# Final PEER value product: tail and late expert blocks moved to the split float32r path, with the g_final load and the miss fallback rescheduled

A Trainium2 kernel in Tile, reviewed for correctness before it was run.

## The reference

~~~python
import jax, jax.numpy as jnp
from jax import lax
import numpy as np
D_MODEL = 2048
BATCH = 1
SEQ = 256
DEPTH = 1
CHUNK = 64
Q_BLOCK = 128
D_CONV = D_MODEL // 2
CONV_GROUPS = 8
CONV_K = 3
QK_NOPE = 128
QK_ROPE = 64
V_HEAD = 128
MLA_HEADS = (D_MODEL // 2) // V_HEAD
D_ATTN_OUT = MLA_HEADS * V_HEAD
Q_LORA = D_MODEL // 4
KV_LORA = D_MODEL // 4
ROPE_THETA = 10000.0
D_MIX = D_CONV + D_ATTN_OUT
IN_SPLIT_SIZES = (D_CONV, D_CONV, D_CONV, Q_LORA, KV_LORA, QK_ROPE)
IN_COLS = sum(IN_SPLIT_SIZES)
PEER_HEADS = 8
PEER_N_KEYS = 128
PEER_N_EXPERTS = PEER_N_KEYS * PEER_N_KEYS
PEER_QDIM = 256
PEER_TOPK = 16
PEER_TOKEN_BLOCK = 128
N_MOD = 6
EPS = 1e-6
NEG_INF = -1e30
kernel_name = 'hybrid_conv_mla_peer_adaln_block'
def rms_norm(x, g):
    x32 = x.astype(jnp.float32)
    y = x32 * lax.rsqrt(jnp.mean(x32 * x32, axis=-1, keepdims=True) + EPS)
    return (y * g.astype(jnp.float32)).astype(x.dtype)
def group_rms_norm(x, g, n_groups):
    shp = x.shape
    xg = x.reshape(shp[:-1] + (n_groups, shp[-1] // n_groups)).astype(jnp.float32)
    y = xg * lax.rsqrt(jnp.mean(xg * xg, axis=-1, keepdims=True) + EPS)
    return (y.reshape(shp) * g.astype(jnp.float32)).astype(x.dtype)
def rope_tables(seq, dim):
    inv = 1.0 / (ROPE_THETA ** (jnp.arange(0, dim, 2, dtype=jnp.float32) / dim))
    ang = jnp.arange(seq, dtype=jnp.float32)[:, None] * inv[None, :]
    return jnp.cos(ang), jnp.sin(ang)
def apply_rope(x, cos, sin):
    x32 = x.astype(jnp.float32)
    x1, x2 = jnp.split(x32, 2, axis=-1)
    out = jnp.concatenate([x1 * cos - x2 * sin, x2 * cos + x1 * sin], axis=-1)
    return out.astype(x.dtype)
def short_conv_mixer(b_gate, c_gate, h, conv_w):
    z = c_gate * h
    seq = z.shape[1]
    zp = jnp.pad(z, ((0, 0), (CONV_K - 1, 0), (0, 0)))
    y = conv_w[0] * zp[:, 0:seq]
    for k in range(1, CONV_K):
        y = y + conv_w[k] * zp[:, k:k + seq]
    return b_gate * y
def mla_attention(q_lat, kv_lat, k_rope_raw, g_q_lat, w_uq, g_kv_lat, w_ukv):
    bsz, seq, _ = q_lat.shape
    q = (rms_norm(q_lat, g_q_lat) @ w_uq).reshape(bsz, seq, MLA_HEADS, QK_NOPE + QK_ROPE)
    q_nope, q_rope = q[..., :QK_NOPE], q[..., QK_NOPE:]
    kv = (rms_norm(kv_lat, g_kv_lat) @ w_ukv).reshape(bsz, seq, MLA_HEADS, QK_NOPE + V_HEAD)
    k_nope, v = kv[..., :QK_NOPE], kv[..., QK_NOPE:]
    cos, sin = rope_tables(seq, QK_ROPE)
    q_rope = apply_rope(q_rope, cos[None, :, None, :], sin[None, :, None, :])
    k_rope = apply_rope(k_rope_raw, cos[None], sin[None])
    scale = (QK_NOPE + QK_ROPE) ** -0.5
    chunk_id = jnp.arange(seq) // CHUNK
    outs = []
    for blk in range(seq // Q_BLOCK):
        q0, q1 = blk * Q_BLOCK, (blk + 1) * Q_BLOCK
        s = (jnp.einsum('bqhd,bkhd->bhqk', q_nope[:, q0:q1], k_nope[:, :q1])
             + jnp.einsum('bqhr,bkr->bhqk', q_rope[:, q0:q1], k_rope[:, :q1])).astype(jnp.float32) * scale
        mask = chunk_id[None, :q1] <= chunk_id[q0:q1, None]
        s = jnp.where(mask, s, NEG_INF)
        p = jax.nn.softmax(s, axis=-1).astype(v.dtype)
        outs.append(jnp.einsum('bhqk,bkhd->bqhd', p, v[:, :q1]))
    o = jnp.concatenate(outs, axis=1)
    return o.reshape(bsz, seq, D_ATTN_OUT)
def peer_ffn(h, w_q, sub_keys, u_tab, v_tab):
    bsz, seq, d = h.shape
    q = (h @ w_q).reshape(bsz, seq, PEER_HEADS, 2, PEER_QDIM // 2)
    scores = jnp.einsum('bshpd,hpnd->bshpn', q, sub_keys).astype(jnp.float32)
    top_v, top_i = lax.top_k(scores, PEER_TOPK)
    cand = top_v[..., 0, :, None] + top_v[..., 1, None, :]
    cand = cand.reshape(bsz, seq, PEER_HEADS, PEER_TOPK * PEER_TOPK)
    best_v, best_i = lax.top_k(cand, PEER_TOPK)
    i1 = jnp.take_along_axis(top_i[..., 0, :], best_i // PEER_TOPK, axis=-1)
    i2 = jnp.take_along_axis(top_i[..., 1, :], best_i % PEER_TOPK, axis=-1)
    expert = i1 * PEER_N_KEYS + i2
    gate = jax.nn.softmax(best_v, axis=-1).astype(h.dtype)
    n_sel = PEER_HEADS * PEER_TOPK
    n_blk = (bsz * seq) // PEER_TOKEN_BLOCK
    hb = h.reshape(n_blk, PEER_TOKEN_BLOCK, d)
    eb = expert.reshape(n_blk, PEER_TOKEN_BLOCK, n_sel)
    gb = gate.reshape(n_blk, PEER_TOKEN_BLOCK, n_sel)
    def token_block(args):
        hx, ids, g = args
        u = u_tab[ids]
        a = jnp.einsum('td,tnd->tn', hx, u)
        act = jax.nn.gelu(a, approximate=False) * g
        return jnp.einsum('tn,tnd->td', act, v_tab[ids])
    out = lax.map(token_block, (hb, eb, gb))
    return out.reshape(bsz, seq, d)
def setup_inputs(seed: int = 0) -> dict:
    key = jax.random.key(seed)
    ks = jax.random.split(key, 20)
    f32 = jnp.float32
    nrm = lambda k, shape, s: jax.random.normal(k, shape, f32) * s
    gain = lambda k, shape: 1.0 + 0.02 * jax.random.normal(k, shape, f32)
    L = DEPTH
    return {
        'x': jax.random.normal(ks[0], (BATCH, SEQ, D_MODEL), f32),
        'c': jax.random.normal(ks[1], (BATCH, D_MODEL), f32),
        'w_ada': nrm(ks[2], (L, D_MODEL, N_MOD * D_MODEL), 0.5 * D_MODEL ** -0.5),
        'b_ada': nrm(ks[3], (L, N_MOD * D_MODEL), 0.02),
        'g_norm_mix': gain(ks[4], (L, D_MODEL)),
        'w_in': nrm(ks[5], (L, D_MODEL, IN_COLS), D_MODEL ** -0.5),
        'conv_w': nrm(ks[6], (L, CONV_K, D_CONV), CONV_K ** -0.5),
        'g_q_lat': gain(ks[7], (L, Q_LORA)),
        'w_uq': nrm(ks[8], (L, Q_LORA, MLA_HEADS * (QK_NOPE + QK_ROPE)), Q_LORA ** -0.5),
        'g_kv_lat': gain(ks[9], (L, KV_LORA)),
        'w_ukv': nrm(ks[10], (L, KV_LORA, MLA_HEADS * (QK_NOPE + V_HEAD)), KV_LORA ** -0.5),
        'g_out_conv': gain(ks[11], (L, D_CONV)),
        'g_out_attn': gain(ks[12], (L, D_ATTN_OUT)),
        'w_out': nrm(ks[13], (L, D_MIX, D_MODEL), D_MIX ** -0.5),
        'g_norm_ffn': gain(ks[14], (L, D_MODEL)),
        'peer_w_q': nrm(ks[15], (L, D_MODEL, PEER_HEADS * PEER_QDIM), D_MODEL ** -0.5),
        'peer_sub_keys': nrm(ks[16], (L, PEER_HEADS, 2, PEER_N_KEYS, PEER_QDIM // 2), (PEER_QDIM // 2) ** -0.5),
        'peer_u': nrm(ks[17], (L, PEER_N_EXPERTS, D_MODEL), D_MODEL ** -0.5),
        'peer_v': nrm(ks[18], (L, PEER_N_EXPERTS, D_MODEL), PEER_HEADS ** -0.5),
        'g_final': gain(ks[19], (D_MODEL,)),
    }
def reference(x, c, w_ada, b_ada, g_norm_mix, w_in, conv_w, g_q_lat, w_uq, g_kv_lat, w_ukv,
              g_out_conv, g_out_attn, w_out, g_norm_ffn, peer_w_q, peer_sub_keys, peer_u, peer_v, g_final):
    split_at = np.cumsum(IN_SPLIT_SIZES)[:-1].tolist()
    c_act = jax.nn.silu(c)
    for l in range(DEPTH):
        mod = c_act @ w_ada[l] + b_ada[l]
        sh_m, sc_m, gt_m, sh_f, sc_f, gt_f = [m[:, None, :] for m in jnp.split(mod, N_MOD, axis=-1)]
        h = rms_norm(x, g_norm_mix[l]) * (1 + sc_m) + sh_m
        proj = h @ w_in[l]
        b_g, c_g, h_c, q_lat, kv_lat, k_rope_raw = jnp.split(proj, split_at, axis=-1)
        conv_out = short_conv_mixer(b_g, c_g, h_c, conv_w[l])
        attn_out = mla_attention(q_lat, kv_lat, k_rope_raw, g_q_lat[l], w_uq[l],
                                 g_kv_lat[l], w_ukv[l])
        merged = jnp.concatenate([group_rms_norm(conv_out, g_out_conv[l], CONV_GROUPS),
                                  group_rms_norm(attn_out, g_out_attn[l], MLA_HEADS)], axis=-1)
        x = x + gt_m * (merged @ w_out[l])
        h2 = rms_norm(x, g_norm_ffn[l]) * (1 + sc_f) + sh_f
        x = x + gt_f * peer_ffn(h2, peer_w_q[l], peer_sub_keys[l], peer_u[l], peer_v[l])
    return rms_norm(x, g_final)
_drawn_inputs = setup_inputs
def setup_inputs(seed=0):
    import zlib
    import numpy as np
    out = dict(_drawn_inputs(seed))
    spreads = {}
    factors = {'g_norm_mix': 6.227,
     'g_q_lat': 8.0,
     'g_kv_lat': 8.0,
     'g_out_conv': 53.746,
     'g_out_attn': 21.419,
     'g_norm_ffn': 24.758,
     'g_final': 24.733}
    for name, (base, spread) in spreads.items():
        noise = np.random.default_rng([zlib.crc32(name.encode()), seed]).standard_normal(out[name].shape)
        drawn = base * np.exp(spread * noise) if base else spread * noise
        out[name] = __import__('jax').numpy.asarray(drawn.astype(out[name].dtype))
    for name, factor in factors.items():
        out[name] = (out[name] * factor).astype(out[name].dtype)
    return out
~~~

## The kernel before

This version passed the check below.

Parts that the change does not touch are left out, as marked.

~~~python
from contextlib import ExitStack
import numpy as np
import concourse.bass as bass
import concourse.tile as tile
from concourse import mybir
from concourse._compat import with_exitstack
F32 = mybir.dt.float32
F32R = mybir.dt.float32r
BF = mybir.dt.bfloat16
U32 = mybir.dt.uint32
I32 = mybir.dt.int32
AF = mybir.ActivationFunctionType
ALU = mybir.AluOpType
AX = mybir.AxisListType
PSUM = bass.MemoryType.PSUM
DRAM = bass.MemoryType.DRAM
D = 2048
T = 256
NC_ = D // 128
EPS = 1e-6
NEG = -1e30
HEADS = 8
PHEADS = 8
TOPK = 16
NBLK = 128
UPART = 48
ABUFS = 7
E2BUFS = 4
HOLD = 2
WRAW = 4
ARBUFS = 0
S2BUFS = 6
SIDE = 3.3
HPP = 60
HPU = 100
CLASSES = ((3, 0, 2), (51, 0, 10), (243, 7, 14), (48, 12, 15), (240, 13, 22), (252, 20, 27), (255, 25, 30),
# ... lines 37 to 39 left out
NSORT = max(hi for _, _, hi in CLASSES)
ORDER = (79, 96, 0, 58, 101, 60, 48, 25, 67, 86, 68, 57, 63, 92, 64, 29, 6, 98, 12, 10, 24, 49, 55, 34, 11, 9, 43,
# ... lines 42 to 44 left out
SORT_FROM = 51
SORT_SIDE = 2.4
TAIL = 2
EARLY = 7
HELD = 5
AHEAD = 8
EARLY_AT = NBLK - 10
RAWS = 11
LATE = 4
ADA_STEPS = (3, 3, 2)
ADA_LAST = (0, 1, 1)
PACE = (48 - sum(ADA_LAST)) / 43.0
ADA_PE = (4, 5, 6, 7, 12, 13, 14, 15)
ABLK = 8
TB = 16
VEC = {}
_off = 0
for _n, _w in (("c", 16), ("b_ada", 80), ("g_norm_mix", 16), ("g_norm_ffn", 16), ("conv_w", 24),
               ("g_q_lat", 4), ("g_kv_lat", 4), ("g_out_conv", 8), ("g_out_attn", 8)):
    VEC[_n] = _off
    _off += _w
NVEC = _off
def plan():
    need = [0] * NSORT
    for m, lo, hi in CLASSES:
        for b in range(lo, hi):
            need[b] |= m
    late = [b for b in range(NSORT) if need[b] == 15][-2:] + [b for b in range(NSORT) if need[b] == 240][-LATE:]
    assert sorted(ORDER + tuple(late)) == list(range(NSORT))
    turns, pairs, singles = [], [[], []], [[] for _ in range(4)]
    def emit(kind, lanes):
        turns.append([(x.pop(0)[0:2] + (kind,)) for x in lanes if x])
    for n, b in enumerate(ORDER):
        for tt in range(2):
            half = need[b] >> 4 * tt & 15
            if half == 15:
                turns.append([(n, tt, "full")])
                continue
            for q in (2 * tt, 2 * tt + 1):
                x = need[b] >> 2 * q & 3
                if x == 3:
                    pairs[q % 2].append((n, q))
                else:
                    for g in (2 * q, 2 * q + 1):
                        if need[b] >> g & 1:
                            singles[g % 4].append((n, g))
        last = n == len(ORDER) - 1
        for kind, lanes in (("pair", pairs), ("single", singles)):
            while all(lanes) or any(x and (last or x[0][0] <= n - HELD) for x in lanes):
                emit(kind, lanes)
    for n, b in enumerate(late):
        turns.append([(len(ORDER) + n, need[b] // 240, "late")])
    return ORDER + tuple(late), turns
class Halves:
    def __init__(self, parts):
        self.parts = parts
    def __getitem__(self, key):
        return self.parts[key[1] // 8][:, key[1] % 8]
def AGENDA(attend, conv_norm):
    return {
        3: [lambda: attend(0, 0)],
        5: [lambda: attend(1, 0)],
        7: [lambda: attend(1, 2)],
        9: [lambda: attend(0, 4)],
        11: [lambda: attend(1, 4)],
        13: [lambda: attend(1, 6)],
        15: [lambda: conv_norm(0, 4, "cn0")],
        17: [lambda: conv_norm(4, 2, "cn1")],
    }
@with_exitstack
def hybrid_block_kernel(
    ctx: ExitStack,
    tc: tile.TileContext,
# ... lines 118 to 130 left out
    b_gtf: bass.AP,
    g_final: bass.AP,
    c_rope: bass.AP,
    c_mask: bass.AP,
    c_mats: bass.AP,
    out: bass.AP,
):
    nc = tc.nc
    V, S, PE = nc.vector, nc.scalar, nc.tensor
    cst = ctx.enter_context(tc.tile_pool(name="cst", bufs=1))
    wp = ctx.enter_context(tc.tile_pool(name="wp", bufs=2))
    psp = ctx.enter_context(tc.tile_pool(name="psp", bufs=8, space=PSUM))
    drp = ctx.enter_context(tc.tile_pool(name="drp", bufs=1, space=DRAM))
    gd = drp.tile([T // TB, 128, 128, TB], F32, name="gd")
    xd = drp.tile([2, 128, 2048], F32, name="xd")
    actd = drp.tile([NBLK * 128, T], F32, name="actd")
    def ps_tile(name):
        return psp.tile([128, 512], F32, tag="ps", name=name)
    ident = cst.tile([128, 128], F32, name="ident")
    ones = cst.tile([128, 128], F32, name="ones")
    V.memset(ones, 1.0)
    iota = cst.tile([128, 128], F32, name="iota")
    nc.gpsimd.iota(iota, pattern=[[1, 128]], base=0, channel_multiplier=0,
                   allow_small_or_imprecise_dtypes=True)
    pidx = cst.tile([128, 1], F32, name="pidx")
    nc.gpsimd.iota(pidx, pattern=[[0, 1]], base=0, channel_multiplier=1,
                   allow_small_or_imprecise_dtypes=True)
    modc = cst.tile([128, 5, 16], F32, name="modc")
    cact = cst.tile([128, 16], F32, name="cact")
# ... lines 160 to 162 left out
    def load_raw(src, name):
        raw = wp.tile([128, 2048], F32, tag="wraw", name=name, bufs=WRAW)
        nc.sync.dma_start(raw, src)
        return raw
    def load_split(src, name, hp=HPP, alloc=None):
        raw = load_raw(src, "r" + name)
        with tc.high_priority(offset=hp):
            if alloc is not None:
                hi, lo = alloc("h" + name), alloc("l" + name)
            else:
                hi = wp.tile([128, 2048], F32R, tag="whi", name="h" + name)
                lo = wp.tile([128, 2048], F32R, tag="wlo", name="l" + name)
            S.activation(hi, raw, AF.Copy)
            V.tensor_tensor(lo, raw, hi.bitcast(F32), ALU.subtract)
        return hi, lo
    def split_to(src, hi, lo):
        S.activation(hi, src, AF.Copy)
        V.tensor_tensor(lo, src, hi.bitcast(F32), ALU.subtract)
    def mm3(dst, w, rhs, ncx, woff=0, sets=None):
        whi, wlo = w
        rhi, rlo = rhs
        sets = sets or (tuple(range(ncx)),)
        for cs in sets:
            for c in cs:
                sl = slice((woff + c) * 128, (woff + c + 1) * 128)
                PE.matmul(dst, lhsT=whi[:, sl], rhs=rhi[:, c], start=(c == sets[0][0]), stop=False)
                PE.matmul(dst, lhsT=whi[:, sl], rhs=rlo[:, c], start=False, stop=False)
            for c in cs:
                sl = slice((woff + c) * 128, (woff + c + 1) * 128)
                PE.matmul(dst, lhsT=wlo[:, sl], rhs=rhi[:, c], start=False, stop=(c == sets[-1][-1]))
    def rstd_of(pool, tag, ss, n, shape, name, bufs):
        def mk(k):
            return pool.tile(shape, F32, tag=tag, name=f"{name}{k}", bufs=bufs)
# ... lines 196 to 204 left out
    def ada_acc(acc, m, k, pool=None):
        if pool is None:
            raw = load_raw(w_ada[m - 2, k], f"ada{m}_{k}")
        else:
            raw = pool.tile([128, 2048], F32, tag="ar", name=f"ada{m}_{k}", bufs=ARBUFS)
            nc.sync.dma_start(raw, w_ada[m - 2, k])
        if k == 0:
            V.tensor_scalar(acc, raw, cact[:, 0:1], None, ALU.mult)
        else:
            V.scalar_tensor_tensor(acc, raw, cact[:, k:k + 1], acc, ALU.mult, ALU.add)
    with tc.tile_pool(name="pre", bufs=1) as pre:
        def s2(name):
            return pre.tile([128, 512], F32, tag="s2", name=name, bufs=S2BUFS)
        def t8(name, dt=F32, shape=(128, 8, 256)):
            return pre.tile(list(shape), dt, tag="t8", name=name, bufs=6)
        vec = pre.tile([128, NVEC], F32, name="vec")
        nc.sync.dma_start(vec, vecs)
        nc.sync.dma_start(ident, c_mats[:, 0])
        perm = pre.tile([128, 128], F32, name="perm")
        zsel = pre.tile([128, 31], F32, name="zsel")
        V.memset(zsel, 0.0)
        V.memset(zsel[:, 15:16], 1.0)
        quad = pre.tile([128, 1], F32, name="quad")
# ... lines 228 to 233 left out
        xt = pre.tile([128, 16, 256], F32, name="xt")
        for i in range(2):
            nc.sync.dma_start(xt[:, 8 * i:8 * i + 8], xT[:, 8 * i:8 * i + 8])
        rope_t = pre.tile([128, 2, 256], F32, name="rope_t")
        mask_t = pre.tile([128, 2, 512], F32, name="mask_t")
# ... lines 239 to 244 left out
        def spawn(gen):
            pending.append(gen)
            step(gen)
        def step(gen):
            if next(gen, StopIteration) is StopIteration:
                pending.remove(gen)
        def tick():
            for gen in list(pending):
                step(gen)
        def drain():
# ... lines 255 to 266 left out
        def ada_cols(m, c0, src):
# ... lines 268 to 271 left out
            if m in (1, 4):
                g = VEC["g_norm_mix" if m == 1 else "g_norm_ffn"] + c0
                V.scalar_tensor_tensor(dst, dst, 1.0, vec[:, g:g + n], ALU.add, ALU.mult)
        def ada_stream(ms):
            for m in ms:
                acc = t8(f"acc{m}", shape=(128, 2048))
# ... lines 278 to 282 left out
        def small(name, n):
            return pre.tile([128, n], F32, tag="sm", name=name, bufs=6)
# ... lines 285 to 304 left out
        def big(tag, name, dt=F32R, shape=(128, 16, 256)):
            return cst.tile(list(shape), dt, tag=tag, name=name)
        def shift_split(src, shift, hi, lo):
            S.activation(hi, src, AF.Identity, bias=shift)
            V.scalar_tensor_tensor(lo, src, shift, hi.bitcast(F32), ALU.add, ALU.subtract)
# ... lines 310 to 320 left out
        r0 = pre.tile([128, 256], F32, name="r0")
# ... lines 322 to 375 left out
        krT = pre.tile([128, 256], F32, name="krT")
        kr2 = pre.tile([128, 2, 256], F32, name="kr2")
        V.memset(kr2, 0.0)
        qrT = pre.tile([128, 4, 256], F32, name="qrT")
# ... lines 380 to 502 left out
        ATT_SCALE = float(192 ** -0.5)
        def attend(qt, h0):
            nk = qt + 1
            kv = 128 * nk
            G = 4 // nk
# ... lines 508 to 518 left out
            st = pre.tile([128, 3, 4], F32, tag="st", name=nm + "st", bufs=3)
            sv = s.rearrange("p (g k) -> p g k", g=G)
            V.tensor_reduce(st[:, 0, :G], sv, AX.X, ALU.max, negate=True)
            for g in range(G):
                S.activation(sv[:, g], sv[:, g], AF.Exp, bias=st[:, 0, g:g + 1],
# ... lines 524 to 580 left out
        for q in range(4):
            nxt = ada_q(q + 1) if q < 3 else ada
            ws0 = {}
            for g in range(NG0):
                for gg_ in range(g, min(NG0, g + (2 if q == 3 else 1))):
                    if gg_ not in ws0:
                        ws0[gg_] = load_split(w_in0[gg_, q], f"win0_{gg_}_{q}")
                whi, wlo = ws0[g]
                if g == 0:
                    for j in range(4):
                        c = 4 * q + j
                        shift_split(xsv[q][j // 2][:, j % 2], modc[:, 0, c:c + 1], h[0][:, c], h[1][:, c])
                for n in range(4):
                    dst = pin[2 * g + n // 2][:, (n % 2) * 256:(n % 2) * 256 + 256]
                    for j in range(4):
                        c = 4 * q + j
                        sl = slice((4 * n + j) * 128, (4 * n + j + 1) * 128)
                        PE.matmul(dst, lhsT=whi[:, sl], rhs=h[0][:, c],
                                  start=(c == 0 and n % 2 == 0), stop=False, skip_group_check=True)
                        PE.matmul(dst, lhsT=whi[:, sl], rhs=h[1][:, c], start=False, stop=False,
                                  skip_group_check=True)
                    for j in range(4):
                        c = 4 * q + j
                        sl = slice((4 * n + j) * 128, (4 * n + j + 1) * 128)
                        PE.matmul(dst, lhsT=wlo[:, sl], rhs=h[0][:, c], start=False, stop=(c == 15),
                                  skip_group_check=True)
                if q == 3:
                    after_in0(g)
                for _ in range((ADA_STEPS if q < 3 else ADA_LAST)[g]):
                    next(nxt, None)
            if q == 0:
                nc.sync.dma_start(perm, c_mats[:, 1])
                nc.sync.dma_start(rope_t, c_rope)
                nc.sync.dma_start(mask_t, c_mask)
        conv_group(0, [pin_nt(9 + i) for i in range(3)])
        conv_group(1)
# ... lines 617 to 619 left out
        vt = pre.tile([128, 2, 1024], F32, tag="t8", name="vt", bufs=6)
# ... lines 621 to 647 left out
        for k in range(2):
            for c in sets[k]:
                sl = slice(c * 128, (c + 1) * 128)
                for dt in range(2):
                    for i in range(2):
                        PE.matmul(pw[dt][:, :256], lhsT=ws[dt][0][:, sl], rhs=mgs[c // 8][i][:, c % 8],
                                  start=(k == 0 and c == sets[0][0] and i == 0), stop=False)
            if k == 0:
                tick()
            for dt in range(2):
                for c in sets[k]:
                    PE.matmul(pw[dt][:, :256], lhsT=ws[dt][1][:, c * 128:(c + 1) * 128], rhs=mgs[c // 8][0][:, c % 8],
                              start=False, stop=(k == 1 and c == sets[1][-1]))
            if k == 0:
                drain()
# ... lines 663 to 675 left out
        h2 = big("T1", "h2hi"), Halves([big(t, "h2lo" + t, F32R, (128, 8, 256)) for t in ("T3a", "T3b")])
        pss1 = ps_tile("x1ss")
        ss_cols(pss1, sacc1, 0)
        rb1 = rstd_bc(rstd_cols(pss1, 2, D, "n1"), (0, 1), "n1b")
        for c in range(0, 16, 2):
            xv = xs1[:, c:c + 2]
            V.tensor_tensor(xv, xv, rb1[:, :256].unsqueeze(1).to_broadcast([128, 2, 256]), ALU.mult)
            for j in range(2):
                shift_split(xv[:, j], modc[:, 3, c + j:c + j + 1], h2[0][:, c + j], h2[1][:, c + j])
        for tt in range(2):
            x1 = t8(f"x1_{tt}", shape=(128, 2048))
            for d4 in range(4):
                p = ps_tile(f"x1p{tt}_{d4}")
                for j in range(4):
                    PE.transpose(p[:, j * 128:(j + 1) * 128],
                                 xt[:, 4 * d4 + j, tt * 128:(tt + 1) * 128], ident)
                S.activation(x1[:, d4 * 512:(d4 + 1) * 512], p, AF.Copy)
            S.dma_start(xd[tt], x1)
    ap_ = ctx.enter_context(tc.tile_pool(name="ap", bufs=1))
    gp = ctx.enter_context(tc.tile_pool(name="gp", bufs=2))
    sp = ctx.enter_context(tc.tile_pool(name="sp", bufs=1))
    def load_tile(name):
        return wp.tile([128, 2048], F32, tag="whi", name=name)
    def a8(name, shape=(128, 8, 256), dt=F32):
        return ap_.tile(list(shape), dt, tag="A", name=name, bufs=ABUFS)
    def g8(name, shape, dt=F32):
        return gp.tile(list(shape), dt, tag="G", name=name)
    keyT = a8("keyT", (128, 16, 128))
    S.dma_start(keyT, keys)
    qT = [a8(f"qT{i}") for i in range(2)]
    sc = [a8(f"sc{i}", (128, 16, 128)) for i in range(2)]
    tks = a8("tks", (128, 2048))
    svs = [tks[:, i * 256:(i + 1) * 256].rearrange("p (h k) -> p h k", k=16) for i in range(2)]
    sis = [tks[:, 512 + i * 256:768 + i * 256].bitcast(U32).rearrange("p (h k) -> p h k", k=16)
           for i in range(2)]
    sifs = [tks[:, 1024 + i * 256:1280 + i * 256].rearrange("p (h k) -> p h k", k=16) for i in range(2)]
    def m1(name, dt=F32):
        return sp.tile([128, 256], dt, tag="m1", name=name, bufs=5)
    def e2(name):
        return sp.tile([128, 512], F32, tag="e2", name=name, bufs=E2BUFS)
    def top16(dv, di, s_, tmp):
        V.max(dv[:, 0:8], s_)
        V.max_index(di[:, 0:8], dv[:, 0:8], s_)
        V.match_replace(tmp, dv[:, 0:8], s_, -3.0e38)
        V.max(dv[:, 8:16], tmp)
        V.max_index(di[:, 8:16], dv[:, 8:16], tmp)
    def key_scores(q4):
        for tt in range(2):
            ps = ps_tile(f"psc{q4}_{tt}")
            for j in range(4):
                hp = 4 * q4 + j
                PE.matmul(ps[:, j * 128:(j + 1) * 128],
                          lhsT=qT[hp // 8][:, hp % 8, tt * 128:(tt + 1) * 128], rhs=keyT[:, hp],
                          start=True, stop=True)
            S.activation(sc[tt][:, 4 * q4:4 * q4 + 4].rearrange("p a b -> p (a b)"), ps, AF.Copy)
    def key_topk(q4):
# ... lines 732 to 734 left out
    for nt in range(16):
# ... lines 736 to 738 left out
        S.activation(qT[nt // 8][:, nt % 8], p[:, :256], AF.Copy)
        if nt % 4 == 0 and nt:
            key_scores(nt // 4 - 1)
        if nt % 4 == 1 and nt > 1:
            key_topk(nt // 4 - 1)
    i1T, i2T, gT = [m1(n) for n in ("i1T", "i2T", "gT")]
    work = cst.tile([128, 4096], F32, tag="T2", name="work")
    picked = work[:, 0:1024].rearrange("p (g i) -> p g i", g=8)
    stages = {}
    def oh_make(tt, q):
        t = tt * 128 + q * 4
        it = iota.unsqueeze(1).to_broadcast([128, 4, 128])
        ohs = []
        for i, src in enumerate((i2T, i1T)):
            oh = e2(f"oh{tt}_{q}") if i else work[:, 2048 + 512 * ((32 * tt + q) % 3):][:, :512]
            oh = oh.rearrange("p (t i) -> p t i", t=4)
            V.tensor_tensor(oh, it, src[:, t:t + 4].unsqueeze(2).to_broadcast([128, 4, 128]), ALU.is_equal)
            ohs.append(oh)
        for j in range(4):
            S.activation(ohs[1][:, j], ohs[1][:, j], AF.Copy, scale=gT[:, t + j:t + j + 1])
        return ohs
    def oh_use(tt, q, ohs):
# ... lines 761 to 765 left out
        for j in range(4):
            keep(PE.matmul(p[:, j * 128:(j + 1) * 128], lhsT=ohs[0][:, j], rhs=ohs[1][:, j],
                          start=True, stop=True))
        S.activation(stage[:, :, qq * 4:(qq + 1) * 4].rearrange("p i t -> p t i"),
                     p.rearrange("p (t i) -> p t i", t=4), AF.Copy)
        if qq == TB // 4 - 1:
            S.dma_start(gd[tt * (128 // TB) + tb], stage)
            gm = picked[:, 4 * tt + tb * TB // 32]
            if tb * TB % 32 == 0:
                V.tensor_reduce(gm, stage, AX.X, ALU.max)
            else:
                mx = e2(f"mx{tt}_{tb}")[:, :128]
                V.tensor_reduce(mx, stage, AX.X, ALU.max)
                V.tensor_tensor(gm, gm, mx, ALU.max)
    def side_steps():
        key_scores(3)
# ... lines 782 to 785 left out
        for tt in range(2):
            V.tensor_copy(sifs[tt], sis[tt])
            tk = sp.tile([128, 2048], F32, tag="tk", name=f"tk{tt}")
# ... lines 789 to 833 left out
            for q in range(32):
                ohs = oh_make(tt, q)
                held.append((tt, q, ohs))
                if len(held) > HOLD:
                    oh_use(*held.pop(0))
                yield 1.2
# ... lines 840 to 851 left out
    def gtf_finish(acc):
        bt = g8("bt", (128, 2048))
        nc.gpsimd.dma_start(bt, b_gtf.partition_broadcast(128))
        for j in range(4):
            p = ps_tile(f"gtfp{j}")
            sl = slice(j * 512, (j + 1) * 512)
            PE.matmul(p, lhsT=ones, rhs=acc[:, sl], start=True, stop=True)
            V.tensor_tensor(acc[:, sl], p, bt[:, sl], ALU.add)
    perm = cst.tile([128, 128], U32, name="perm_idx")
    miss = cst.tile([128, 1], I32, name="miss")
    def sort_steps():
        nk = len(CLASSES) + 1
        cls = work[:, 2048:2048 + 64 * nk].bitcast(BF).rearrange("p (k i) -> p k i", k=nk)
        flat = sp.tile([128, 512], BF, tag="m1", name="tri", bufs=5)
# ... lines 866 to 868 left out
        lims = work[:, 1408:1408 + 2 * nk]
        nc.sync.dma_start(lims, c_mats[:, 2, 0:2 * nk])
        V.tensor_single_scalar(work[:, 0:1024], work[:, 0:1024], 0.0, ALU.is_gt)
        V.memset(picked[:, :, NBLK - TAIL:], 0.0)
        quart = e2("quart").rearrange("p (q i) -> p q i", q=4)
        pp = picked.rearrange("p (q s) i -> p q s i", s=2)
        V.tensor_tensor(quart, pp[:, :, 0], pp[:, :, 1], ALU.max)
        yield 3.0
        keys = [work[:, 1536 + 128 * i:1664 + 128 * i] for i in range(2)]
# ... lines 878 to 913 left out
        most = work[:, 1728:1729]
        V.tensor_reduce(most, over, AX.X, ALU.max)
        V.tensor_single_scalar(most, most, 0.0, ALU.is_gt)
        V.tensor_copy(miss, most)
# ... lines 918 to 931 left out
        for k4 in range(0, nk, 4):
            pr = ps_tile(f"rank{k4}")
            keep(PE.matmul(pr, lhsT=tri, rhs=cls[:, k4:k4 + 4].rearrange("p k i -> p (k i)"), start=True, stop=False,
                          skip_group_check=True))
            for k in range(4):
                keep(PE.matmul(pr[:, k * 128:(k + 1) * 128], lhsT=tot[:, k4 + k:k4 + k + 1].to_broadcast([128, 128]),
                              rhs=tri, start=False, stop=(k == 3), skip_group_check=True))
            yield 2.6
            if waiting is not None:
                collect(*waiting)
            waiting = (k4, pr)
# ... lines 943 to 954 left out
        it = iota.unsqueeze(1).to_broadcast([128, 4, 128])
        late = None
        def invert(ch, oh, vals):
            for i in range(4):
                keep(PE.matmul(pi[:, :256], lhsT=oh[:, 0, i], rhs=vals[:, i].rearrange("p a b -> p (a b)"),
                              start=(ch == 0 and i == 0), stop=(ch == 31 and i == 3)))
        for ch in range(32):
            isl = slice(ch * 4, (ch + 1) * 4)
            oh = sp.tile([128, 2, 4, 128], BF, tag="e2", name=f"sl{ch}", bufs=E2BUFS)
            vals = sp.tile([128, 4, 2, 128], BF, tag="e2", name=f"sv{ch}", bufs=E2BUFS)
# ... lines 965 to 968 left out
            V.tensor_tensor(vals[:, :, 1], oh[:, 1], iota[:, isl].unsqueeze(2).to_broadcast([128, 4, 128]),
                            ALU.mult)
            if late is not None:
                invert(*late)
            late = (ch, oh, vals)
            yield 2.4
        yield 2.4
        invert(*late)
        yield 6.0
        pf = work[:, 1280:1408]
# ... lines 979 to 984 left out
    def pay(x):
        nonlocal budget
        budget += x
        while budget > 0:
            st = next(side, None)
            if st is None:
                break
            budget -= st
    ab = []
    ggs = {}
    def ask(k):
        gg = ggs[k] = g8(f"gg{k}", (128, T // TB, ABLK, TB))
        keep(nc.gpsimd.dma_start(gg, gd[:, :, k * ABLK:(k + 1) * ABLK, :].rearrange("tb p i t -> p tb i t")))
    def weigh(k, n=ABLK):
        gg = ggs.pop(k)
        av = ab[k].rearrange("p i (a t) -> p i a t", t=TB)
        gv = gg.rearrange("p a i t -> p i a t")
        keep(V.tensor_tensor(av[:, :n], av[:, :n], gv[:, :n], ALU.mult))
        put(k, n)
        return av, gv
    def put(k, n):
        keep(nc.gpsimd.dma_start(actd[k * ABLK * 128:(k * ABLK + n) * 128].rearrange("(i p) t -> p i t", p=128),
                                ab[k][:, :n]))
    zero = e2("zero")
    V.memset(zero, 0.0)
    S.dma_start(actd[(NBLK - TAIL) * 128:].rearrange("(i p) t -> p i t", p=128),
                zero.rearrange("p (i t) -> p i t", i=TAIL))
    NG = NBLK // ABLK
    asks, weighs = {}, {}
    for k in range(NG):
        at = max(UPART + 3 + k * (NBLK - TAIL - 3 - UPART) // NG, min(8 * k + 9, NBLK - TAIL - 1))
        asks.setdefault(at - 3, []).append(k)
        if k < NG - 1:
            weighs.setdefault(at, []).append(k)
    v_rows = peer_v.rearrange("b p d -> (b p) d")
    main, turns = plan()
    raws, ms = [], []
    until = [max(i for i, p in enumerate(turns) if any(x[0] == n for x in p)) for n in range(len(main))]
    early = []
    def index(b):
        return bass.IndirectOffsetOnAxis(ap=perm[:, b:b + 1], axis=0)
    def fetch_raw(n):
        if EARLY - 2 <= n < EARLY:
            if not early:
                early.append(cst.tile([128, 2, 2048], F32, tag="T2", name="early"))
            raw = early[0][:, n - EARLY + 2]
        elif n >= EARLY and (n - EARLY) % RAWS in (0, 1, 4, 5):
            raw = wp.tile([128, 2048], F32, tag="wraw", name=f"rv{n}", bufs=WRAW)
        else:
            raw = a8(f"rv{n}", (128, 2048))
        raws.append(raw)
        keep(nc.gpsimd.indirect_dma_start(raw, None, v_rows, index(main[n])))
    def fetch_m(n):
        if n % 16 == 0:
            ms.append(g8(f"mc{n}", (128, 8, 256)))
        elif n % 8 == 0:
            ms.append(cst.tile([128, 8, 256], F32, tag="T3a" if n % 32 == 8 else "T3b", name=f"mc{n}"))
        keep(nc.gpsimd.indirect_dma_start(ms[-1][:, n % 8], None, actd[:, :], index(main[n])))
    for i1 in range(NBLK):
        if i1 % ABLK == 0:
            ab.append(a8(f"A{i1}"))
        w = load_split(peer_u[i1], f"u{i1}", HPU)
        p = ps_tile(f"pu{i1}")
        mm3(p[:, :256], w, h2, 16)
        S.activation(ab[-1][:, i1 % ABLK], p[:, :256], AF.Gelu)
        if i1 < UPART:
            pay(SIDE)
            continue
        if i1 == UPART:
            for _ in side:
                pass
            gtf = sp.tile([128, 2048], F32, tag="tk", name="gtf")
# ... lines 1057 to 1063 left out
        if i1 == EARLY_AT:
            for _ in side:
                pass
            for n in range(EARLY):
                fetch_raw(n)
        if i1 == NBLK - TAIL - 1:
            last = weigh(NG - 1, ABLK - TAIL)
        if i1 >= NBLK - TAIL:
            r = i1 % ABLK
            keep(V.tensor_tensor(last[0][:, r], last[0][:, r], last[1][:, r], ALU.mult))
        if i1 >= SORT_FROM:
            pay(SORT_SIDE)
        if i1 % 2 == 0:
            next(gts, None)
        if i1 == NBLK - 10:
            for _ in gts:
                pass
            gtf_finish(gtf)
    for _ in side:
        pass
    po = [ps_tile(f"po{i}") for i in range(8)]
    SIZE = {"full": 128, "late": 128, "pair": 64, "single": 32}
    def product(raw, m, at, kind, d4, start=False, stop=False):
        size = SIZE[kind]
        tt, row = at * size // 128, at * size % 128
        keep(PE.matmul(po[tt * 4 + d4][row:row + size], lhsT=m[:, at * size:(at + 1) * size],
                       rhs=raw[:, d4 * 512:(d4 + 1) * 512], start=start, stop=stop, skip_group_check=True,
                       tile_position=None if size == 128 else (0, row)))
    def product3(parts, tt):
        hi, lo, m = parts
        for mi, r in ((0, hi), (0, lo), (1, hi)):
            for d4 in range(4):
                keep(PE.matmul(po[tt * 4 + d4], lhsT=m[:, mi, tt * 128:(tt + 1) * 128],
                               rhs=r[:, d4 * 512:(d4 + 1) * 512], start=False, stop=False, skip_group_check=True))
    for n in range(EARLY):
        fetch_m(n)
    tails = [load_raw(peer_v[NBLK - TAIL + i], f"rvd{i}") for i in range(TAIL)]
    for i in range(TAIL):
        for tt in range(2):
            for d4 in range(4):
                product(tails[i], ab[-1][:, ABLK - TAIL + i], tt, "late", d4, start=(i == 0))
    asked = EARLY
    oacc = None
    fulls = [n for n in range(len(main)) if any((n, tt, "full") in p for p in turns for tt in range(2))]
    parts = {}
    third = []
    def prepare(k):
        n = fulls[k]
        if k % 3 < 2:
            hi = wp.tile([128, 2048], F32R, tag="whi", name=f"hv{n}")
            lo = wp.tile([128, 2048], F32R, tag="wlo", name=f"lv{n}")
        else:
            if not third:
                third.append(cst.tile([128, 2, 2048], F32R, tag="T1", name="third"))
            hi, lo = third[0][:, 0], third[0][:, 1]
        m = sp.tile([128, 2, 256], F32R, tag="e2", name=f"mv{n}", bufs=E2BUFS)
        split_to(raws[n], hi, lo)
        split_to(ms[n // 8][:, n % 8], m[:, 0], m[:, 1])
        parts[n] = hi, lo, m
    end_of = {tt: max(i for i, p in enumerate(turns) for n, at, k in p if at * SIZE[k] // 128 == tt) for tt in range(2)}
    at_if = next(i for i, p in enumerate(turns) if max(x[0] for x in p) + AHEAD >= len(main) - 1)
    at_late = next(i for i, p in enumerate(turns) if p[0][2] == "late")
    rest = []
    for b in range(NBLK):
        have = {at * SIZE[k] // 32 + j for n, at, k in sum(turns, []) if main[n] == b for j in range(SIZE[k] // 32)}
        rest.append((b, [g for g in range(8) if g not in have]))
    def home_free(n, i):
        if n < EARLY:
            return True
        before = n - RAWS
        if before < EARLY:
            before = {13: 0, 14: 1, 15: 2, 16: 3, 17: 4}.get(n, -1)
        return before < 0 or until[before] < i
    i = 0
    while i < len(turns):
        group = turns[i:i + 1] if i < len(turns) - 2 else turns[i:]
        now = max(x[0] for p in group for x in p)
        while asked < len(main) and asked <= now + AHEAD and home_free(asked, i):
            fetch_raw(asked)
            fetch_m(asked)
            asked += 1
        assert asked > now
        done = sum(until[n] < i for n in fulls)
        while len(parts) < min(len(fulls), done + 3) and fulls[len(parts)] < asked:
            prepare(len(parts))
        if group[0][0][2] == "full":
            n, tt, _ = group[0][0]
            product3(parts[n], tt)
        else:
            for d4 in range(4):
                for k, p in enumerate(group):
                    for n, at, kind in p:
                        product(raws[n], ms[n // 8][:, n % 8], at, kind, d4,
                                stop=end_of[at * SIZE[kind] // 128] == i + k)
        if oacc is None and all(until[n] <= i for n in range(EARLY - 2, EARLY)):
            oacc = cst.tile([128, 2, 2048], F32, tag="T2", name="oacc")
            for tt in range(2):
                nc.sync.dma_start(oacc[:, tt], xd[tt])
        if i == at_if:
            flag = nc.values_load(miss[0:1, 0:1], min_val=0, max_val=1)
            xr = g8("xr", (128, 2048))
            with tc.If(flag > 0):
                xm = e2("xm")
                for rb, gs in rest:
                    if gs:
                        nc.gpsimd.indirect_dma_start(xr, None, v_rows, index(rb))
                        nc.gpsimd.indirect_dma_start(xm[:, :256], None, actd[:, :], index(rb))
                        for g in gs:
                            for d4 in range(4):
                                product(xr, xm[:, :256], g, "single", d4)
        if i == at_late:
            gfin = load_tile("gfin")
            nc.sync.dma_start(gfin, g_final.partition_broadcast(128))
        i += len(group)
    def add_up(po, j, tt, name):
        ds_ = slice(j * 512, (j + 1) * 512)
        tmp = e2(name)
        V.tensor_tensor(tmp, po[tt * 4 + j], gtf[:, ds_], ALU.mult)
        V.tensor_tensor(oacc[:, tt, ds_], oacc[:, tt, ds_], tmp, ALU.add)
    for tt in range(2):
        fs = sp.tile([128, 4], F32, tag="fs", name=f"fs{tt}", bufs=2)
        for d4 in range(4):
            add_up(po, d4, tt, f"ev{tt}_{d4}")
            S.activation(po[tt * 4 + d4], oacc[:, tt, d4 * 512:(d4 + 1) * 512], AF.Square, accum_out=fs[:, d4:d4 + 1])
        fsum = sp.tile([128, 1], F32, tag="fsum", name=f"fsum{tt}", bufs=2)
        V.tensor_reduce(fsum, fs, AX.X, ALU.add)
        r = rstd_of(sp, "frs", fsum, D, [128, 1], f"fr{tt}", 4)
        for d4 in range(4):
            ds_ = slice(d4 * 512, (d4 + 1) * 512)
            V.tensor_tensor(oacc[:, tt, ds_], oacc[:, tt, ds_], gfin[:, ds_], ALU.mult)
        for hf in range(2):
            hs = slice(hf * 1024, (hf + 1) * 1024)
            if hf:
                S.activation(oacc[:, tt, hs], oacc[:, tt, hs], AF.Copy, scale=r)
            else:
                V.tensor_scalar(oacc[:, tt, hs], oacc[:, tt, hs], r, None, ALU.mult)
            (S if hf else nc.sync).dma_start(out[tt * 128:(tt + 1) * 128, hs], oacc[:, tt, hs])
def _col(a):
    a = np.asarray(a).reshape(-1, 128)
# ... lines 1203 to 1207 left out
def _consts():
# ... lines 1209 to 1213 left out
    rope[:, 0] = np.tile(cos, (4, 1))
# ... lines 1215 to 1219 left out
    mask[:, 0] = np.tile(m0, (1, 4))
    mask[:, 1] = np.tile(m1, (1, 2))
    mats = np.zeros((128, 3, 128), f)
    lims = [128 * lo for _, lo, _ in CLASSES] + [-1] + [128 * hi for _, _, hi in CLASSES] + [1 << 15]
    mats[:, 2, :len(lims)] = np.array(lims)
    mats[:, 0] = np.eye(128, dtype=f)
    pm = np.zeros((128, 128), f)
# ... lines 1227 to 1230 left out
def kernel(**inputs):
# ... lines 1232 to 1265 left out
    named = [("xT", xT), ("vecs", vecs), ("w_ada", w_ada), ("w_ada01", ada01), ("w_in", w_in), ("w_in0", w_in0), ("w_uq", uq), ("w_ukv", ukv),
             ("w_out", w_out), ("w_q", w_q), ("keys", keys), ("peer_u", pu), ("peer_v", pv),
             ("b_gtf", a["b_ada"][0][5 * D:]), ("g_final", a["g_final"]),
             ("c_rope", rope), ("c_mask", mask), ("c_mats", mats)]
    nc = _bacc.Bacc("TRN2", target_bir_lowering=False, num_devices=1)
    arrays, args = {}, []
    for name, arr in named:
        arr = np.ascontiguousarray(arr)
        arrays[f"in_{name}_dram"] = arr
        args.append(nc.dram_tensor(f"in_{name}_dram", arr.shape, _mybir.dt.from_np(arr.dtype),
                                   kind="ExternalInput").ap())
    args.append(nc.dram_tensor("out_0_dram", (T, D), _mybir.dt.from_np(np.dtype("float32")),
# ... lines 1278 to 1283 left out
~~~

## The change

The change runs the two unsorted tail blocks and the six held-back "late" blocks through the three-term float32r product (`product3`) that the other full blocks already use, in place of plain fp32 matmuls. The tails become entries -2 and -1 of `fulls`, are split by `prepare` before the first `fetch_m` gathers, and open the eight `po` accumulators. `g_final` moves to an "A" slot, since the "whi" slots now hold split operands until the end. It is loaded, together with the fallback test, as soon as every gather has been asked for.

~~~diff
--- before.py
+++ after.py
@@ -63,8 +63,9 @@
                ("g_q_lat", 4), ("g_kv_lat", 4), ("g_out_conv", 8), ("g_out_attn", 8)):
     VEC[_n] = _off
     _off += _w
 NVEC = _off
+SIZE = {"full": 128, "pair": 64, "single": 32}
 def plan():
     need = [0] * NSORT
     for m, lo, hi in CLASSES:
         for b in range(lo, hi):
@@ -92,9 +93,9 @@
         for kind, lanes in (("pair", pairs), ("single", singles)):
             while all(lanes) or any(x and (last or x[0][0] <= n - HELD) for x in lanes):
                 emit(kind, lanes)
     for n, b in enumerate(late):
-        turns.append([(len(ORDER) + n, need[b] // 240, "late")])
+        turns.append([(len(ORDER) + n, need[b] // 240, "full")])
     return ORDER + tuple(late), turns
 class Halves:
     def __init__(self, parts):
         self.parts = parts
@@ -693,10 +694,8 @@
             S.dma_start(xd[tt], x1)
     ap_ = ctx.enter_context(tc.tile_pool(name="ap", bufs=1))
     gp = ctx.enter_context(tc.tile_pool(name="gp", bufs=2))
     sp = ctx.enter_context(tc.tile_pool(name="sp", bufs=1))
-    def load_tile(name):
-        return wp.tile([128, 2048], F32, tag="whi", name=name)
     def a8(name, shape=(128, 8, 256), dt=F32):
         return ap_.tile(list(shape), dt, tag="A", name=name, bufs=ABUFS)
     def g8(name, shape, dt=F32):
         return gp.tile(list(shape), dt, tag="G", name=name)
@@ -1081,31 +1080,25 @@
             gtf_finish(gtf)
     for _ in side:
         pass
     po = [ps_tile(f"po{i}") for i in range(8)]
-    SIZE = {"full": 128, "late": 128, "pair": 64, "single": 32}
     def product(raw, m, at, kind, d4, start=False, stop=False):
         size = SIZE[kind]
         tt, row = at * size // 128, at * size % 128
         keep(PE.matmul(po[tt * 4 + d4][row:row + size], lhsT=m[:, at * size:(at + 1) * size],
                        rhs=raw[:, d4 * 512:(d4 + 1) * 512], start=start, stop=stop, skip_group_check=True,
                        tile_position=None if size == 128 else (0, row)))
-    def product3(parts, tt):
+    def product3(parts, tt, start, stop):
         hi, lo, m = parts
-        for mi, r in ((0, hi), (0, lo), (1, hi)):
+        for t, (mi, r) in enumerate(((0, hi), (0, lo), (1, hi))):
             for d4 in range(4):
                 keep(PE.matmul(po[tt * 4 + d4], lhsT=m[:, mi, tt * 128:(tt + 1) * 128],
-                               rhs=r[:, d4 * 512:(d4 + 1) * 512], start=False, stop=False, skip_group_check=True))
-    for n in range(EARLY):
-        fetch_m(n)
+                               rhs=r[:, d4 * 512:(d4 + 1) * 512], start=start and t == 0, stop=stop and t == 2,
+                               skip_group_check=True))
     tails = [load_raw(peer_v[NBLK - TAIL + i], f"rvd{i}") for i in range(TAIL)]
-    for i in range(TAIL):
-        for tt in range(2):
-            for d4 in range(4):
-                product(tails[i], ab[-1][:, ABLK - TAIL + i], tt, "late", d4, start=(i == 0))
-    asked = EARLY
     oacc = None
-    fulls = [n for n in range(len(main)) if any((n, tt, "full") in p for p in turns for tt in range(2))]
+    fulls = list(range(-TAIL, 0)) + [n for n in range(len(main))
+                                     if any((n, tt, "full") in p for p in turns for tt in range(2))]
     parts = {}
     third = []
     def prepare(k):
         n = fulls[k]
@@ -1116,14 +1109,21 @@
             if not third:
                 third.append(cst.tile([128, 2, 2048], F32R, tag="T1", name="third"))
             hi, lo = third[0][:, 0], third[0][:, 1]
         m = sp.tile([128, 2, 256], F32R, tag="e2", name=f"mv{n}", bufs=E2BUFS)
-        split_to(raws[n], hi, lo)
-        split_to(ms[n // 8][:, n % 8], m[:, 0], m[:, 1])
+        split_to(raws[n] if n >= 0 else tails[n], hi, lo)
+        split_to(ms[n // 8][:, n % 8] if n >= 0 else ab[-1][:, ABLK + n], m[:, 0], m[:, 1])
         parts[n] = hi, lo, m
+    for k in range(TAIL):
+        prepare(k)
+    for n in range(EARLY):
+        fetch_m(n)
+    asked = EARLY
+    for n in range(-TAIL, 0):
+        for tt in range(2):
+            product3(parts[n], tt, n == -TAIL, False)
     end_of = {tt: max(i for i, p in enumerate(turns) for n, at, k in p if at * SIZE[k] // 128 == tt) for tt in range(2)}
-    at_if = next(i for i, p in enumerate(turns) if max(x[0] for x in p) + AHEAD >= len(main) - 1)
-    at_late = next(i for i, p in enumerate(turns) if p[0][2] == "late")
+    gfin = None
     rest = []
     for b in range(NBLK):
         have = {at * SIZE[k] // 32 + j for n, at, k in sum(turns, []) if main[n] == b for j in range(SIZE[k] // 32)}
         rest.append((b, [g for g in range(8) if g not in have]))
@@ -1142,14 +1142,14 @@
             fetch_raw(asked)
             fetch_m(asked)
             asked += 1
         assert asked > now
-        done = sum(until[n] < i for n in fulls)
+        done = sum(n < 0 or until[n] < i for n in fulls)
         while len(parts) < min(len(fulls), done + 3) and fulls[len(parts)] < asked:
             prepare(len(parts))
         if group[0][0][2] == "full":
             n, tt, _ = group[0][0]
-            product3(parts[n], tt)
+            product3(parts[n], tt, False, end_of[tt] == i)
         else:
             for d4 in range(4):
                 for k, p in enumerate(group):
                     for n, at, kind in p:
@@ -1158,9 +1158,11 @@
         if oacc is None and all(until[n] <= i for n in range(EARLY - 2, EARLY)):
             oacc = cst.tile([128, 2, 2048], F32, tag="T2", name="oacc")
             for tt in range(2):
                 nc.sync.dma_start(oacc[:, tt], xd[tt])
-        if i == at_if:
+        if gfin is None and asked == len(main):
+            gfin = a8("gfin", (128, 2048))
+            nc.sync.dma_start(gfin, g_final.partition_broadcast(128))
             flag = nc.values_load(miss[0:1, 0:1], min_val=0, max_val=1)
             xr = g8("xr", (128, 2048))
             with tc.If(flag > 0):
                 xm = e2("xm")
@@ -1170,11 +1172,8 @@
                         nc.gpsimd.indirect_dma_start(xm[:, :256], None, actd[:, :], index(rb))
                         for g in gs:
                             for d4 in range(4):
                                 product(xr, xm[:, :256], g, "single", d4)
-        if i == at_late:
-            gfin = load_tile("gfin")
-            nc.sync.dma_start(gfin, g_final.partition_broadcast(128))
         i += len(group)
     def add_up(po, j, tt, name):
         ds_ = slice(j * 512, (j + 1) * 512)
         tmp = e2(name)
~~~

## The check

The check is the build for the chip, then a run in the instruction-level simulator with its race detector on. The run must end, and the outputs must be finite and agree with the reference within bounds. The ways it can end:

A. it passes
B. a data race: two accesses to the same memory (SBUF, PSUM or DRAM) that nothing orders, a PSUM bank conflict among them
C. a semaphore race: a wait that different increments can meet, or an increment or clear that is not ordered with a wait and can change what the wait sees
D. deadlock or hang: instructions wait on each other for ever, whether the build finds the cycle, the simulator stops, or the run times out
E. NaN or inf turns up in an output or on the way
F. wrong values: finite, but they differ from the reference by more than the check allows
G. a read of memory that was never written or still holds another tile's data, or an access out of bounds
H. the build refuses the kernel: no space, an operand or instruction that the hardware rules do not allow, or a check of the builder such as low-precision accumulation
I. the chip stops the program with an error

## The review, before the run

**Consumption of the turn list (least trusted).** The loop still forms `group = turns[i:i + 1] if i < len(turns) - 2 else turns[i:]`, so the last trip takes two turns. Formerly both had kind "late" and went to the `else` branch, which walks `for k, p in enumerate(group)`. `plan()` now labels them "full", so the trip enters `if group[0][0][2] == "full"`.

That branch reads only `n, tt, _ = group[0][0]` and calls `product3` once. Then `i += len(group)` adds 2 and the loop ends.

With L turns, `late` holds two blocks of need 15 followed by four of need 240:
- Turns L-6 and L-5 belong to tt 0, and L-4 to L-1 belong to tt 1.
- At i = L-2 the block `len(main) - 2` is multiplied.
- Turn L-1, block `len(main) - 1` on tokens 128..255, is never multiplied. It is fetched and can be split, but no matmul reads it.

The fallback does not restore it. `rest` builds `have` from all of `turns`, so that block counts as covered, and the `If` runs only when `miss` is set.

The stop flag shows the same mismatch. `end_of[1]` is L-1, but i never takes that value, so `stop=end_of[tt] == i` is never true for tt 1. The Trainium skill's PSUM page measures `last_mm` as having no effect, and these matmuls pass `skip_group_check=True`. The lost stop alone should therefore be harmless.

**Size of the error.** A need-240 block is a packed run of 128 sorted experts used by tokens 128..255. Class 240 spans both upper quarters, so a full block of it loses at least 256 token-expert terms. `g_norm_ffn` is scaled by about 25, which makes the gates peaked and the PEER term large beside x. Several tokens lose a dominant expert, giving finite errors far above rounding.

**Accumulator opening: safe.** The first product is `product3(parts[-2], tt, True, False)`. It starts only on t == 0, on all 128 rows of each of four banks per tt. Later terms accumulate.

**Tail operands: safe.** `tails[-2]`, `tails[-1]` and `ab[-1][:, ABLK + n]` resolve to slices 6 and 7, the blocks weighed at the end. Shapes match `m[:, 0]`, and the split is the one already used for other full blocks.

**whi/wlo/T1 slots: safe.** `done` counts the two negatives at once, so k runs to at most done + 2. k = 3 and 4 reuse the slots of k = 0 and 1, whose products already stand earlier in program order. `third` takes T1 after the last `mm3` has read h2hi.

**e2: safe.** At most three live `mv` tiles plus `xm` fill the 4 buffers.

**A and wraw slots: safe for the gathers.** ab14, rv0..rv4 and ab15 are seven A tiles, and ab15 is now freed by the splits. rv11 and rv12 reuse the tails' wraw slots. `home_free` is unchanged.

**gfin in "A": doubtful.** It is the eighth claimant and is asked for before the `If`, when some of the last eleven raws may be unread. `home_free` proves only that block `len(main) - 12` is finished. The load sits on SP, nothing inside the `If` reads it, and no later gather needs an A slot. It can wait until a raw is released. A cycle would need the scheduler to hold the `If` behind this DMA.

**Placement of the If: safe.** `asked == len(main)` is reached by the final trip because of `assert asked > now`. `xr` takes a G slot whose old mc tile is finished. The `po` banks are already open.

**Removed names.** `load_tile`, `at_if` and `at_late` have no other visible use. `SIZE` at module level covers every kind that `plan` emits.

**Races.** All memory is Tile tiles with tracked dependencies, and no manual semaphores are added.

Chances: A 2%, B 1%, C 0.5%, D 4%, E 0.5%, F 88%, G 1.5%, H 2%, I 0.5%.

Forecast: F

## The result

The version gave wrong values.

~~~text
output 0 (1, 256, 2048): relative error 4.742e-02 (under 2e-2 is asked for); farthest at (0, 157, 1236): 4.603794097900391 for 94.87052154541016
~~~

## The repair

A later version passed the same check. Against the failing version:

~~~diff
--- before.py
+++ after.py
@@ -1081,25 +1081,27 @@
     for _ in side:
         pass
     po = [ps_tile(f"po{i}") for i in range(8)]
     def product(raw, m, at, kind, d4, start=False, stop=False):
         size = SIZE[kind]
         tt, row = at * size // 128, at * size % 128
         keep(PE.matmul(po[tt * 4 + d4][row:row + size], lhsT=m[:, at * size:(at + 1) * size],
                        rhs=raw[:, d4 * 512:(d4 + 1) * 512], start=start, stop=stop, skip_group_check=True,
                        tile_position=None if size == 128 else (0, row)))
-    def product3(parts, tt, start, stop):
-        hi, lo, m = parts
-        for t, (mi, r) in enumerate(((0, hi), (0, lo), (1, hi))):
-            for d4 in range(4):
-                keep(PE.matmul(po[tt * 4 + d4], lhsT=m[:, mi, tt * 128:(tt + 1) * 128],
-                               rhs=r[:, d4 * 512:(d4 + 1) * 512], start=start and t == 0, stop=stop and t == 2,
-                               skip_group_check=True))
+    def product3(group, start=False, last=None):
+        for d4s in ((range(4),) if len(group) == 1 else [(d4,) for d4 in range(4)]):
+            for k, (n, tt, _) in enumerate(group):
+                hi, lo, m = parts[n]
+                for t, (mi, r) in enumerate(((0, hi), (0, lo), (1, hi))):
+                    for d4 in d4s:
+                        keep(PE.matmul(po[tt * 4 + d4], lhsT=m[:, mi, tt * 128:(tt + 1) * 128],
+                                       rhs=r[:, d4 * 512:(d4 + 1) * 512], start=start and t == 0,
+                                       stop=k == last and t == 2, skip_group_check=True))
     tails = [load_raw(peer_v[NBLK - TAIL + i], f"rvd{i}") for i in range(TAIL)]
     oacc = None
     fulls = list(range(-TAIL, 0)) + [n for n in range(len(main))
                                      if any((n, tt, "full") in p for p in turns for tt in range(2))]
     parts = {}
     third = []
     def prepare(k):
         n = fulls[k]
         if k % 3 < 2:
@@ -1114,19 +1116,19 @@
         split_to(ms[n // 8][:, n % 8] if n >= 0 else ab[-1][:, ABLK + n], m[:, 0], m[:, 1])
         parts[n] = hi, lo, m
     for k in range(TAIL):
         prepare(k)
     for n in range(EARLY):
         fetch_m(n)
     asked = EARLY
     for n in range(-TAIL, 0):
         for tt in range(2):
-            product3(parts[n], tt, n == -TAIL, False)
+            product3([(n, tt, 0)], n == -TAIL)
     end_of = {tt: max(i for i, p in enumerate(turns) for n, at, k in p if at * SIZE[k] // 128 == tt) for tt in range(2)}
     gfin = None
     rest = []
     for b in range(NBLK):
         have = {at * SIZE[k] // 32 + j for n, at, k in sum(turns, []) if main[n] == b for j in range(SIZE[k] // 32)}
         rest.append((b, [g for g in range(8) if g not in have]))
     def home_free(n, i):
         if n < EARLY:
             return True
@@ -1141,20 +1143,20 @@
         while asked < len(main) and asked <= now + AHEAD and home_free(asked, i):
             fetch_raw(asked)
             fetch_m(asked)
             asked += 1
         assert asked > now
         done = sum(n < 0 or until[n] < i for n in fulls)
         while len(parts) < min(len(fulls), done + 3) and fulls[len(parts)] < asked:
             prepare(len(parts))
         if group[0][0][2] == "full":
-            n, tt, _ = group[0][0]
-            product3(parts[n], tt, False, end_of[tt] == i)
+            ends = [k for k in range(len(group)) if end_of[group[k][0][1]] == i + k]
+            product3([p[0] for p in group], last=ends[0] if ends else None)
         else:
             for d4 in range(4):
                 for k, p in enumerate(group):
                     for n, at, kind in p:
                         product(raws[n], ms[n // 8][:, n % 8], at, kind, d4,
                                 stop=end_of[at * SIZE[kind] // 128] == i + k)
         if oacc is None and all(until[n] <= i for n in range(EARLY - 2, EARLY)):
             oacc = cst.tile([128, 2, 2048], F32, tag="T2", name="oacc")
             for tt in range(2):
~~~

## Why

**The fault.** The main loop pairs its last two turns: `group = turns[i:i + 1] if i < len(turns) - 2 else turns[i:]`. Before the change, the six turns from `late` had kind "late". The last trip therefore went to the `else` branch, whose `for k, p in enumerate(group)` handles both turns.

The change relabels them: `turns.append([(len(ORDER) + n, need[b] // 240, "full")])`. The last trip now takes `if group[0][0][2] == "full":`. That branch reads one entry, `n, tt, _ = group[0][0]`, and calls `product3` once. Then `i += len(group)` adds 2 and the loop ends.

**The count.** Let L be `len(turns)`. `late` holds two blocks of need 15, where `15 // 240` gives tt 0. After them come `LATE = 4` blocks of need 240, which give tt 1. They occupy turns L-6 to L-1.

At i = L-2 the trip holds turns L-2 and L-1, both for tt 1. Block `len(main) - 2` is multiplied and block `len(main) - 1` is not. The latter is still gathered, because `assert asked > now` counts both turns.

It is also split. At that trip every entry of `fulls` but the last two counts in `done` (the tails through `n < 0`, the others through `until[n] < i`), so `done + 3` exceeds `len(fulls)`. Only its matmuls are absent.

The fallback does not supply them. `have` is built from `sum(turns, [])`, so the block counts as covered. The fallback's instructions also run only when `flag > 0`.

**From there to the message.** `po[4]` to `po[7]` lack the terms of 128 sorted experts for tokens 128..255. `add_up` scales the sums by `gtf` and adds them to `oacc`, and the final norm then acts on the wrong row. Everything stays finite. The farthest element, `(0, 157, 1236): 4.603794097900391 for 94.87052154541016`, lies in token 157, inside the tt 1 half. Only that one element is printed, so the spread over other tokens is not shown.

**The lost stop.** `end_of[1]` is L-1, a value i never takes, so `end_of[tt] == i` never holds for tt 1. The failing run still read those banks and ended with only the value comparison reported. The Trainium skill's PSUM page says that `last_mm` has no observable effect on hardware.

**The repair.** The cure is the pair `product3([p[0] for p in group], last=ends[0] if ends else None)` and `for k, (n, tt, _) in enumerate(group):`. The last trip now issues all three terms for both blocks. This restores the missing arithmetic and does not merely quiet the check.

The `ends` list and `stop=k == last and t == 2` put the stop on the last block of tt 1. They tidy the flag, and nothing shown says that values depend on it. The `d4s` expression only orders the last pair bank by bank. The call `product3([(n, tt, 0)], n == -TAIL)` adapts the tails to the new signature, with the same start.

The repair leaves the "A" slot of `gfin`, the place of the `If`, the tail splits and the slot rotation as they were, and that version passed. None of them is the cause.

**Not settled.** No run shown has the missing product restored without the stop change. How many token-expert terms the lost block held depends on the drawn gates and on sorting lines that are left out.

## On a chip

Yes, the chip would compute the same wrong sums: the matmuls of the last late block are never emitted when the kernel is built, so tokens 128..255 silently lose that block's contribution. This rests on the code.

## The review in hindsight

The review was right. The deciding step was to follow the relabelled kind into the loop and compare how much of `group` each branch consumes with how far i advances: "calls `product3` once. Then `i += len(group)` adds 2 and the loop ends." Its place for the error, tokens 128..255, agrees with the printed element in token 157. It also ruled out the fallback through `have` and judged the lost stop harmless; the failing run, which ended with only wrong values reported, gives no sign against that.

One figure was firmer than the visible code allows. "a full block of it loses at least 256 token-expert terms" assumes that every slot of the block holds an expert used in both upper quarters. The lines that assign classes and ranks are left out, so the visible code does not show that. The forecast did not need that number.

The doubt over `gfin` as a further claimant of the "A" slots was given a small chance. The failing run ended, and the repaired version passed with that code unchanged.

## What to carry to other kernels

When a change gives items a new kind, list every branch that dispatches on the kind and check that each one consumes all that the loop step advances over. A branch that reads only element 0 is correct only while every group that reaches it has one element, so work the last trip out with its real group length. Coverage computed from the plan, as `have` is here, does not show that the work was emitted; compare the plan with the matmuls issued.
